# A change to a kernel

A Trainium2 kernel in raw Bass. Each change is traced through the code before it is run; then its result is given, and at the end why.

## The inputs

From the reference program:

~~~python
D_MODEL = 1024
BATCH = 1
SEQ = 1024
DEPTH = 1
DEC_BATCH = 1
DEC_SEQ = 512
PAST_LEN = 128
MIX_WIDTH = D_MODEL
HEAD_DIM = 64
D_FOURIER = MIX_WIDTH // 2
D_LRU = MIX_WIDTH - D_FOURIER
N_FOURIER_HEADS = D_FOURIER // HEAD_DIM
N_LRU_HEADS = D_LRU // HEAD_DIM
D_IN = D_FOURIER + 2 * D_LRU
CONV_WIDTH = 4
CONV_PAD_LEFT = 2
CONV_PAD_RIGHT = CONV_WIDTH - 1 - CONV_PAD_LEFT
LRU_C = 8.0
D_FF = 4 * D_MODEL
N_MOD = 6
EPS = 1e-6
kernel_name = "hybrid_fnet_rglru_adaln_encoder"
_drawn_inputs = setup_inputs
def setup_inputs(seed: int = 0) -> dict:
    key = jax.random.key(seed)
    ks = jax.random.split(key, 24)
    f32 = jnp.float32
    nrm = lambda k, shape, scale: (jax.random.normal(k, shape, f32) * scale).astype(f32)
    a0 = jax.random.uniform(ks[18], (DEPTH, 2, D_LRU), f32, 0.9, 0.999)
    return {
        "x_prompt": nrm(ks[0], (BATCH, SEQ, D_MODEL), 1.0),
        "x_sample": nrm(ks[1], (DEC_BATCH, DEC_SEQ, D_MODEL), 1.0),
        "c_prompt": nrm(ks[2], (BATCH, D_MODEL), 1.0),
        "c_sample": nrm(ks[3], (DEC_BATCH, D_MODEL), 1.0),
        "g_mix": 1.0 + nrm(ks[4], (DEPTH, D_MODEL), 0.02),
        "g_mlp": 1.0 + nrm(ks[5], (DEPTH, D_MODEL), 0.02),
        "w_mod": nrm(ks[6], (DEPTH, D_MODEL, N_MOD * D_MODEL), 0.5 * D_MODEL ** -0.5),
        "b_mod": nrm(ks[7], (DEPTH, N_MOD * D_MODEL), 0.02),
        "w_in": nrm(ks[8], (DEPTH, D_MODEL, D_IN), D_MODEL ** -0.5),
        "w_fourier": nrm(ks[9], (DEPTH, N_FOURIER_HEADS, HEAD_DIM, HEAD_DIM), HEAD_DIM ** -0.5),
        "conv_w": nrm(ks[10], (DEPTH, CONV_WIDTH, D_LRU), 0.5),
        "conv_b": nrm(ks[11], (DEPTH, D_LRU), 0.02),
        "w_rgate": nrm(ks[12], (DEPTH, 2, N_LRU_HEADS, HEAD_DIM, HEAD_DIM), HEAD_DIM ** -0.5),
        "b_rgate": nrm(ks[13], (DEPTH, 2, N_LRU_HEADS, HEAD_DIM), 0.02),
        "w_igate": nrm(ks[14], (DEPTH, 2, N_LRU_HEADS, HEAD_DIM, HEAD_DIM), HEAD_DIM ** -0.5),
        "b_igate": nrm(ks[15], (DEPTH, 2, N_LRU_HEADS, HEAD_DIM), 0.02),
        "lru_lambda": jnp.log(a0) - jnp.log1p(-a0),
        "w_out": nrm(ks[16], (DEPTH, MIX_WIDTH, D_MODEL), MIX_WIDTH ** -0.5),
        "w_ff1": nrm(ks[17], (DEPTH, D_MODEL, D_FF), D_MODEL ** -0.5),
        "w_ff2": nrm(ks[19], (DEPTH, D_FF, D_MODEL), D_FF ** -0.5),
        "g_final": 1.0 + nrm(ks[20], (D_MODEL,), 0.02),
    }
def setup_inputs(seed=0):
    import zlib
    import numpy as np
    out = dict(_drawn_inputs(seed))
    spreads = {}
    factors = {'g_mix': 8.0,
     'g_mlp': 18.057,
     'conv_b': 3.863,
     'b_rgate': 23.038,
     'b_igate': 8.0,
     'g_final': 8.049}
    for name, (base, spread) in spreads.items():
        noise = np.random.default_rng([zlib.crc32(name.encode()), seed]).standard_normal(out[name].shape)
        drawn = base * np.exp(spread * noise) if base else spread * noise
        out[name] = __import__('jax').numpy.asarray(drawn.astype(out[name].dtype))
    for name, factor in factors.items():
        out[name] = (out[name] * factor).astype(out[name].dtype)
    return out
~~~

## The kernel

This version passes the check below. Parts that the changes do not touch are left out, as marked.

~~~python
from contextlib import ExitStack
import numpy as np
import concourse.bass as bass
from concourse import mybir
F32 = mybir.dt.float32
F32R = mybir.dt.float32r
ALU = mybir.AluOpType
ACT = mybir.ActivationFunctionType
AX = mybir.AxisListType
P = 128
CH = 512
SEQS = (1024, 512)
OFFS = (0, 1024)
T = sum(SEQS)
NCH = T // CH
SEQ_OF = (0, 0, 1)
D = 1024
KD = D // P
DF = 512
FT = DF // P
# ... lines 21 to 27 left out
NMOD = 6
NTILE = 3 * FT
ORDER = (0, 2, 1)
QC = CH // 2
HTOK = T // 2
NPAIR = NB // 2
GF = 4
REST = 4
JOBS = [(0, 0, CH)] + [(p, 0, HTOK) for p in range(1, NPAIR)]
JOBS.insert(REST + 1, (0, CH, HTOK))
# ... lines 38 to 43 left out
NHID = 11
NSTEP = 7 * NPAIR // GF
SUM1, SUM2 = 4, 5
W2_PARTS = ((A11,), (A21, A22, A11), (A11, A21), (A22,), (A12,), (SUM1,), (A12, SUM2))
W2_ADDS = (0, 2, 1, 0, 0, 0, 1)
RAWS = 6
# ... lines 50 to 55 stand in the diff
         ((3, 0, CH),))
BANK_ORDER = (3, 4, 5, 0, 1, 2)
NU = len(BANK_ORDER)
UNITS_OF = (2, 3, 5, 6)
TILES = [FT + j // 2 if j % 2 == 0 else 2 * FT + j // 2 for j in range(2 * FT)] + list(range(FT))
PADL, PADR = 2, 1
UPAD = (0, PADL + SEQS[0] + PADR)
UPADW = UPAD[1] + PADL + SEQS[1] + PADR
QS = CH // 2
NE, TC = QS + 1, QS + 2
# ... lines 66 to 79 left out
SHIFT1, SCALE1, GATE1, SHIFT2, SCALE2, GATE2 = range(NMOD)
def build_encoder(nc, vec_d, xT_d, w_mod_d, w_mod1_d, w_in_d, w_gate_d, w_four_d, w_out_d, w_ff1_d, w_ff2_d,
# ... lines 82 to 86 left out
    at = {}
    def place(name, shape, dtype, offset):
        at[name] = offset
# ... lines 90 to 97 left out
    ident = fixed("ident", [P, P])
    dft_head = fixed("dft_head", [P, 2, P])
    c_silu = fixed("c_silu", [P, KD, 32])
    mod = fixed("mod", [P, NMOD, KD, 2])
# ... lines 102 to 109 left out
    rc_half = fixed("rc_half", [P, 6])
    A0 = cur[0]
    QT = 4 * T
# ... lines 113 to 124 left out
    rr = place("rr", [P, T], F32, X0)
    ii = place("ii", [P, T], F32, X0 + QT)
    aa = place("aa", [P, T], F32, X0 + 2 * QT)
    qq = place("qq", [P, T], F32, X0 + 3 * QT)
    uc_at = (X0 + 4 * QT,) * (FT - 1) + (W0 + HALF + (4 * UPADW + 511) // 512 * 512,)
    uc = [place(f"uc{f}", [P, T], F32, o) for f, o in enumerate(uc_at)]
    hf = place("hf", [P, T], F32, X0 + 5 * QT)
    uc_hi = place("uc_hi", [P, T], F32R, X0 + 6 * QT)
    uc_lo = place("uc_lo", [P, T], F32R, X0 + 7 * QT)
    yr = place("yr", [P, FT, T], F32, W0)
# ... lines 135 to 137 left out
    sp = place("sp", [P, 6, 2 * FT], F32, e0 + 64)
# ... lines 139 to 169 left out
    u_f = [place("u_f0", [P, T], F32, s0 + 10240), place("u_f1", [P, T], F32, W0 + HALF),
           place("u_f2", [P, T], F32, X0 + 6 * QT), place("u_f3", [P, T], F32, X0 + 7 * QT)]
    HT = T // 2
# ... lines 173 to 185 left out
    def table(tile, i, n):
        odd, t = divmod(i, 2)
        even = (TC, QS)[t]
        at = 2 * t * (TC + QS) + n * (even + QS) + odd * even
        return tile[:, at:at + (QS if odd else even)]
# ... lines 191 to 207 left out
    WO_ORDER = (0, 1, 2, 8, 9, 10, 3, 11, 6, 7, 12, 13, 4, 5, 14, 15)
# ... lines 209 to 275 left out
    x2 = place("x2", [P, KD, T], F32, W0)
# ... lines 277 to 280 left out
    fin_s = place("fin_s", [P, QC], F32, hin_at[1] + 6144)
# ... lines 282 to 286 left out
    ps = ctx.enter_context(nc.psum_tensor("bank", [P, 8 * CH], F32))
    bank = [ps[:, i * CH:(i + 1) * CH] for i in range(8)]
# ... lines 289 to 311 left out
    norm_bc = sem("norm_bc")
# ... lines 313 to 364 left out
    st_sum = [[sem(f"st_sum{i}_{g}") for g in range(GF)] for i in range(2)]
    hin_hi_done, hin_lo_done = sem("hin_hi_done"), sem("hin_lo_done")
    ff2_mm, ff2_evac = sem("ff2_mm"), sem("ff2_evac")
    fin_sqd, fin_added = sem("fin_sqd"), sem("fin_added")
    big_r, big_ps = sem("big_r"), sem("big_ps")
    small_sqd = sem("small_sqd")
    last_evac, small_r = sem("last_evac"), sem("small_r")
    scaled, y_done_p = sem("scaled"), sem("y_done_p")
    y_done = sem("y_done")
# ... lines 374 to 377 left out
    NN = NCH
# ... lines 379 to 425 left out
    def _(sp):
# ... lines 427 to 434 left out
        for h, s in enumerate((ld_x[0], ld_x0)):
            rows = xT_d[h * FT * P:(h + 1) * FT * P, 0:CH]
            sp.dma_start(x[:, 0, h * FT:(h + 1) * FT, :], rows.rearrange("(k p) n -> p k n", p=P)).then_inc(s, 16)
# ... lines 438 to 480 left out
        def load_wo(i):
# ... lines 482 to 485 left out
            half, d = divmod(WO_ORDER[i], KD)
            k0 = FT * (1 - half)
# ... lines 488 to 498 left out
        def load_w1(q, blocks):
            pair = JOBS[q][0]
            for b in blocks:
                half = b % 2
                src = w_ff1_d[(b // 2) * NPAIR + pair, :, half * FT * P:(half + 1) * FT * P]
# ... lines 504 to 513 left out
        def w2_freed(m):
            n = next(i for i in range(NSTEP) if first_load(i + 1) > m)
            j, g = divmod(n, GF)
            at = m - first_load(n)
            if j == 1 and at == 0:
                sp.wait_ge(w2_sum, sums_before(n) + 2)
                sp.wait_ge(st_sum[0][g], 16)
            elif at == 1:
# ... lines 522 to 526 left out
        def load_w2(n):
            j, g = divmod(n, GF)
            for at, b in enumerate(W2_PARTS[j]):
                m = first_load(n) + at
# ... lines 531 to 534 left out
                if b < SUM1:
                    tiles = slice((b % 2) * NPAIR + GF * g, (b % 2) * NPAIR + GF * (g + 1))
                    src = w_ff2_d[tiles, :, (b // 2) * CH:(b // 2 + 1) * CH].rearrange("t p n -> p t n")
                else:
                    sp.wait_ge(st_sum[b - SUM1][g], 16)
                    src = sum_d[b - SUM1, :, GF * g:GF * (g + 1)]
                sp.dma_start(w2_raw[m % RAWS][:], src).then_inc(ld_w2[m % RAWS], 16)
        def load_hin(n):
            j, g = divmod(n, GF)
            if n < 3:
                sp.wait_ge(ff1_mm, 7 * (NJ - 1) + (P5, P3, P6)[n] + 1)
            else:
                sp.wait_ge(ff2_mm, NU * (n - 2))
            sp.wait_ge(st_hid[j], 16 * (1 + max(q for q in range(NJ) if JOBS[q][0] // GF == g)))
            sp.dma_start(hin[n % 3][:], hid_d[j, :, GF * g:GF * (g + 1)]).then_inc(ld_hin[n % 3], 16)
# ... lines 550 to 552 left out
        def store_sums(n):
            g = n % GF
            for i in range(2):
                m = first_load(n) + 2 * i
                sp.wait_ge(w2_sum, sums_before(n) + i + 1)
                sp.dma_start(sum_d[i, :, GF * g:GF * (g + 1)], w2_raw[m % RAWS][:]).then_inc(st_sum[i][g], 16)
# ... lines 559 to 595 left out
        for dst, src in ((x2[:, :, 0:CH], x_mid[:, 0]), (x2[:, :, CH:HTOK], x_mid[:, 1, :, 0:QC]),
                         (x2[:, :, HTOK:HTOK + CH], x_mid[:, 2]), (x2[:, :, HTOK + CH:T], x_mid[:, 1, :, QC:CH])):
            sp.dma_start(dst, src).then_inc(ld_xmid, 16)
        for n in range(3, NSTEP):
            load_step(n)
            if (n - 1) // GF == 1:
                store_sums(n - 1)
        for q in range(4):
            sp.wait_ge(y_done, 2 * q + 2)
            sp.dma_start(rows_of(q, 0, HTOK), x2[:, 2 * q:2 * q + 2, 0:HTOK]).then_inc(st_y[q], 16)
        def store_big(d, e):
            rows = yT_d[d * P:e * P, 2 * CH:T].rearrange("(k p) n -> p k n", p=P)
            sp.dma_start(rows, x2[:, d:e, HTOK:HTOK + CH]).then_inc(st_big, 16)
        sp.wait_ge(y_done_p, 1)
        store_big(5, 6)
        sp.wait_ge(y_done, KD + 2)
        store_big(0, 2)
        sp.wait_ge(y_done_p, 3)
        store_big(6, 8)
        sp.wait_ge(y_done, KD + 4)
        store_big(2, 4)
        sp.wait_ge(y_done, KD + 5)
        store_big(4, 5)
        for q in (1, 3):
            if q == 3:
                sp.wait_ge(y_done_p, NPOOL + NSMALL)
            else:
                sp.wait_ge(y_done, KD + 6)
            sp.dma_start(rows_of(q, HTOK, 2 * CH), x2[:, 2 * q:2 * q + 2, HTOK + CH:T]).then_inc(st_y[q], 16)
        sp.wait_ge(st_big, 5 * 16)
        for q in range(4):
            sp.wait_ge(st_y[q], 32)
    @block.tensor
    def _(pe):
        def three(out, w_hi, w_lo, v_hi, v_lo, first, last):
# ... lines 631 to 646 left out
        def norm_spread(n):
            pe.wait_ge(rc_done, n + 1)
            for b in range(4):
                m = pe.matmul(norm_bank(n)[:, b * P:(b + 1) * P], rc[:, b:b + 1].to_broadcast([P, P]), ident[:],
                              start=True, stop=True)
            m.then_inc(norm_bc, 1)
# ... lines 653 to 691 left out
        def mod_transpose(r):
            pe.wait_ge(mod_rows, NQ + r)
            after(pe, gate_sig, (0, LRU_ALL // 2, LRU_ALL)[r] * 2 * NCH)
            for b in range(4):
                m = pe.transpose(bank[NBK][:, b * P:(b + 1) * P], mod_row[:, b * P:(b + 1) * P], ident[:])
# ... lines 697 to 705 left out
        def gates(g, gate):
# ... lines 707 to 712 left out
            for c in range(NCH):
                after(pe, gate_sig, (2 * g + gate - 1) * NCH + c + 1)
                cols = slice(c * CH, (c + 1) * CH)
# ... lines 716 to 761 left out
        def pq(f):
# ... lines 763 to 768 left out
            for i, parts in enumerate((((0, 0),), ((1, 0),), ((0, 1), (1, 1)))):
# ... lines 770 to 775 left out
                for t, s in parts:
                    for n in range(SEQS[s] // 2 // P):
                        cols = slice(HOFF[s] + n * P, HOFF[s] + (n + 1) * P)
# ... lines 779 to 788 left out
        def eo(f):
# ... lines 790 to 794 left out
            for t in range(2):
# ... lines 796 to 799 left out
                for n in range(2):
                    w = slice(n * P, (n + 1) * P)
                    three_more(even[:, t * QS:t * QS + (TC, QS)[t]], pq_hi[b][:, t, w], pq_lo[b][:, t, w],
                               table(tab_hi, t, n), table(tab_lo, t, n), t == 0 and n == 0, t == 1 and n == 1)
                for n in range(2):
                    w = slice((2 + n) * P, (3 + n) * P)
# ... lines 806 to 810 left out
            for t in range(2):
                for n in range(2):
                    w = slice((2 * t + n) * P, (2 * t + n + 1) * P)
# ... lines 814 to 816 left out
        def out_half(c, d, half, b, first, last):
            for kk in range(FT):
                k = FT * (1 - half) + kk
                q = half * KD + d
# ... lines 821 to 823 left out
        def out_first(d):
# ... lines 825 to 829 left out
            pe.wait_ge(wo_lo_done, WO_ORDER.index(d) + 1)
# ... lines 831 to 842 left out
        for d in range(KD):
            pe.wait_ge(wo_lo_done, WO_ORDER.index(KD + d) + 1)
# ... lines 845 to 863 left out
        def ff1_product(q, i):
# ... lines 865 to 887 left out
            for part in parts:
# ... lines 889 to 891 left out
                out = ps[:, buf + CH * part:buf + (CH, HTOK)[part]]
                for kk in range(FT):
                    w = slice(kk * P, (kk + 1) * P)
# ... lines 895 to 909 left out
        def fin_spread(h):
            pe.wait_ge(rstd_done, h + 1)
            for b in range(6):
                m = pe.matmul(ps[:, 6 * CH + b * P:6 * CH + (b + 1) * P], rc_half[:, b:b + 1].to_broadcast([P, P]),
                              ident[:], start=True, stop=True)
            m.then_inc(norm_bc, 1)
        def ff2_step(n):
            j, g = divmod(n, GF)
            pe.wait_ge(w2_lo_done, n + 1)
            pe.wait_ge(hin_lo_done, n + 1)
            for u, k in enumerate(BANK_ORDER):
# ... lines 921 to 924 left out
                elif g == 0:
                    pe.wait_ge(ff2_evac, NU * (j - 1) + u + 1)
                fresh = j in (0, 4, 5) and g == 0
                at = k * CH
                for i, (dd, o, size) in enumerate(BANKS[k]):
                    for t in range(GF):
# ... lines 931 to 947 stand in the diff
            ff2_step(n)
            if n == 21:
                fin_sum(0)
            elif n == 22:
                fin_spread(0)
        for n in (NSTEP - 2, NSTEP - 1):
            pe.wait_ge(w2_lo_done, n + 1)
            pe.wait_ge(hin_lo_done, n + 1)
            for k in LAST_ORDER[:4]:
                m = last_part(n, k, n == NSTEP - 1)
                if n == NSTEP - 1:
                    m.then_inc(ff2_mm, 1)
        last_part(NSTEP - 2, LAST_ORDER[4], False)
        pe.wait_ge(fin_added, 14)
# ... lines 962 to 969 stand in the diff
        for i in range(4):
            pe.wait_ge(small_sqd, i + 1)
            for b in range(2):
                m = pe.matmul(bank[7][:, b:b + 1], fin_b[:, i, b * P:(b + 1) * P], ones[:, 0:1],
# ... lines 974 to 984 stand in the diff
            c = chunk_of(n)
            if n < NN:
                act.wait_ge(ld_x0 if c == 0 and k >= FT else ld_x[c], 16)
            else:
                act.wait_ge(out_evac, (n - NN) * KD + k + 1)
            if shared(n):
# ... lines 991 to 1007 left out
        def split_win_hi(j):
# ... lines 1009 to 1017 left out
            act.activation(win_hi[win_of(j)][:].rearrange("p k m -> p (k m)"), raw[:], ACT.Copy
                           ).then_inc(win_hi_done, 1)
        def split_wg_hi(f):
# ... lines 1021 to 1023 left out
            act.activation(wg_hi[:].rearrange("p g m -> p (g m)"), wg_raw[:], ACT.Copy).then_inc(wg_hi_done, 1)
# ... lines 1025 to 1029 left out
        act.activation(rc_half[:, 0:1], eps[:], ACT.Sqrt)
        def mod_copy(n):
            act.wait_ge(mod_mm, n + 1 if n < NQ else mod_count((n - NQ + 2) * KD - 1))
            after(act, mod_tr, n)
            act.activation(mod_row[:], bank[MB][:], ACT.Copy).then_inc(mod_rows, 1)
        def front_hi(c, q):
            s = SEQ_OF[c]
            for k in (2 * q, 2 * q + 1):
                act.wait_ge(xn_done, scaled_count(c, k))
                act.activation(hi(c, k), x[:, c, k, :], ACT.Identity, bias=mod[:, SHIFT1, k, s:s + 1]
                               ).then_inc(hhi_done, 1)
        def copy_rstd(n):
            act.wait_ge(norm_bc, n + 1)
            act.activation(rstd_sb[n][:], norm_bank(n)[:], ACT.Copy).then_inc(rstd_copied, 1)
# ... lines 1044 to 1077 left out
        def evac_in(j):
            for c in range(NCH):
# ... lines 1080 to 1082 left out
                cols = slice(c * CH, (c + 1) * CH)
                if j < 2 * FT and j % 2 == 0:
                    s = SEQ_OF[c]
                    after(act, conv_done, j // 2)
                    o = UPAD[s] + PADL + c * CH - OFFS[s]
                    act.activation(u_pad[:, o:o + CH], src, ACT.Copy).then_inc(in_evac, 1)
                elif j < 2 * FT:
                    act.activation(yr[:, j // 2, cols], src, ACT.Gelu_apprx_tanh).then_inc(in_evac, 1)
                else:
# ... lines 1092 to 1098 left out
                    act.activation(u_f[f][:, cols], src, ACT.Copy).then_inc(in_evac, 1)
# ... lines 1100 to 1142 left out
        def fold_split_hi(f):
# ... lines 1144 to 1148 left out
            act.activation(fold_hi[f][:].rearrange("p t n -> p (t n)"),
                           fold[f][:].rearrange("p t n -> p (t n)"), ACT.Copy).then_inc(fold_hi_done, 1)
        def table_hi():
            act.wait_ge(ld_tab, 32)
            act.wait_ge(ld_sin, 32)
            for i in range(6):
                src, hi_part, _ = table_parts(i)
                act.activation(hi_part, src, ACT.Copy).then_inc(tab_hi_done, 1)
# ... lines 1157 to 1193 left out
        def edge_out():
            act.wait_ge(edge_mm, 1)
            src = bank[NBK][:, 0:2 * FT].rearrange("p (f e) -> p f e", e=2)
            for s in range(2):
                for sign in range(2):
                    m = act.activation(bias_e[:, :, s, sign], src[:, :, s], ACT.Copy,
                                       scale=SEQS[s] ** -0.5 * (1 - 2 * sign))
            m.then_inc(bias_done, 1)
        def copy_e(f):
            act.wait_ge(bias_done, 1)
            even, odd = (bank[i] for i in EO_BANKS[f % 2])
            for s in range(2):
# ... lines 1206 to 1211 left out
                if s == 0:
                    act.activation(e_odd[:], odd[:, 0:QS], ACT.Copy)
                edges = yf[:, 2, f, 0:QS + 1:QS] if s else yf[:, 0:2, f, 0]
                act.activation(edges, src[:, 0:NE:QS], ACT.Identity, bias=bias_e[:, f, s, 0:1]).then_inc(e_done, 1)
        def mix_split_hi(c):
            for f in range(FT):
                act.activation(hi_r[:, c, f, :], yr[:, f, c * CH:(c + 1) * CH], ACT.Copy).then_inc(mixr_hi, 1)
# ... lines 1219 to 1243 left out
        for c in range(NCH):
            for f in range(FT):
                act.activation(mix_hi_f[:, c, f, :], yf[:, c, f, :], ACT.Copy).then_inc(mixf_hi, 1)
            split_wo_hi(12 + c)
        split_wo_hi(15)
        def modulate(n, tiles=range(KD)):
            c = chunk_of(n)
            s = SEQ_OF[c]
            for k in tiles:
                m = n * KD + k
                act.wait_ge(xn_done, xn_count(n) + k + 1)
                act.activation((h2_f, h2_r)[k // FT][:, c, k % FT, :], n_t[k % 2][:], ACT.Identity,
                               bias=mod[:, SHIFT2, k, s:s + 1]).then_inc(hhi_done, 1)
        def token_hi(i, part):
# ... lines 1258 to 1262 left out
            act.activation(v_hi, v, ACT.Copy).then_inc(op_hi, 1)
        def split_w1_hi(q, i):
# ... lines 1265 to 1276 left out
            act.activation(w1_hi[o % 4][:], src[:], ACT.Copy).then_inc(w1_hi_done, 1)
        def ff1_out(q, i, j, step):
# ... lines 1279 to 1284 left out
            act.activation(hid_tile(j, q)[:, c0:c1], ps[:, buf + c0:buf + c1], ACT.Relu if i == P4 else ACT.Copy
# ... lines 1286 to 1320 left out
        def split_w2_hi(n):
# ... lines 1322 to 1324 left out
            else:
                act.wait_ge(ff2_mm, NU * (n - 1))
            if W2_ADDS[n // GF]:
# ... lines 1328 to 1330 left out
            m += 2 if n // GF == 1 else 0
            act.activation(w2_hi[n % 2][:], w2_raw[m % RAWS][:], ACT.Copy).then_inc(w2_hi_done, 1)
        def split_hin_hi(n):
# ... lines 1334 to 1339 left out
            else:
                act.wait_ge(ff2_mm, NU * (n - 2))
            act.activation(hin_hi[n % 3][:], hin[n % 3][:], ACT.Copy).then_inc(hin_hi_done, 1)
        def fin_square(h, e):
            d = FT * (1 - e // 4) + DD[e % 4]
            j = (3, 4, 5, 6)[2 * h + e // 4]
            act.wait_ge(ff2_evac, NU * j + (e - 3 if h and e > 3 else UNITS_OF[e % 4]))
# ... lines 1347 to 1349 left out
                act.wait_ge(fin_added, 7 * h + e - 2)
            elif h > 0:
                act.wait_ge(fin_added, 7)
            size = CH if h and e > 3 else HTOK
            act.activation((fin_acc if e == 0 else fin_sq[e % 2])[:, 0:size], x2[:, d, h * HTOK:h * HTOK + size],
                           ACT.Square).then_inc(fin_sqd, 1)
# ... lines 1356 to 1368 stand in the diff
            act.wait_ge(norm_mm, 2 * NN + h + 1)
            after(act, rstd_done, h)
            act.activation(sd_half[:], bank[6][:, 0:6], ACT.Sqrt, bias=eps[:], scale=1.0 / D).then_inc(sd_done, 1)
        ff1_out(0, P1, S_B11, T1)
        split_w1_hi(0, P7)
        root(2 * NN - 1)
# ... lines 1375 to 1423 left out
        for n in range(NSTEP):
            if n + 1 < NSTEP - 1:
# ... lines 1426 to 1432 left out
            elif n == 25:
# ... lines 1434 to 1438 left out
                for d in range(KD - NPOOL, KD):
                    act.wait_ge(fin_sqd, KD + 4)
                    act.activation(x2[:, d, HTOK:HTOK + CH], x2[:, d, HTOK:HTOK + CH], ACT.Identity,
                                   scale=vec[:, V_GFIN + d:V_GFIN + d + 1]).then_inc(scaled, 1)
                for d in (6, 7, 4, 5):
                    scale_small(d)
# ... lines 1445 to 1449 left out
        act.activation(bank[6][:], fin_r[:], ACT.Copy).then_inc(big_ps, 1)
        for u in range(2):
            for i in range(2):
                small_square(u, i)
            if u == 0:
                for d in (2, 3):
# ... lines 1456 to 1465 stand in the diff
        own = [0]
        def mark(ins):
            own[0] += 1
            ins.then_inc(dve_own, 1)
            return own[0]
        def chain(ins):
# ... lines 1472 to 1474 left out
        def add_square(n, k):
            after(dve, sq_added, adds_v(n) + k - 1)
            dve.wait_ge(sq_done, n * KD + k + 1)
            dve.tensor_tensor(n_acc[:], n_acc[:], n_sq[k % 2][:], ALU.add).then_inc(sq_added, 1)
        def rstd(n):
            dve.wait_ge(sd_done, n + 1)
            after(dve, norm_bc, n)
            dve.reciprocal(rc[:], sd[:]).then_inc(rc_done, 1)
        def amplitude(dst, g, scale):
            for s in range(2):
                m = dve.scalar_tensor_tensor(dst[:, :, s], mod[:, scale, :, s], 1.0, vec[:, g:g + KD], ALU.add,
                                             ALU.mult)
            m.then_inc(amp_set, 1)
        def mod_columns(r):
# ... lines 1489 to 1491 left out
            dst = mod[:, 2 * r:2 * r + 2, :, :].rearrange("p i (h b) s -> p i h b s", h=2)
            for s in range(2):
                for i in range(2):
                    m = dve.tensor_tensor(dst[:, i, :, :, s], src[:, i, :, :, s], bm[:, i], ALU.add)
# ... lines 1496 to 1499 left out
        dve.tensor_reduce(pick[:], ident[:].rearrange("p (g r) -> p r g", g=4)[:, 0:2, :], AX.X, ALU.add)
        lam = vec[:, V_LAM:V_LAM + 2 * FT]
        chain(dve.tensor_scalar(sp[:, 2, :], lam, -1.0, None, ALU.mult))
# ... lines 1503 to 1505 left out
        for s in range(2):
            m = dve.tensor_tensor(c_silu[:, :, s], vec[:, V_C + s * KD:V_C + (s + 1) * KD],
                                  c_sig[:, s * KD:(s + 1) * KD], ALU.mult)
        m.then_inc(vec_dve, 1)
        def mod_quarter_columns(q):
            dve.wait_ge(mod_tr, q + 1)
            tiles = slice(2 * q, 2 * q + 2)
            src = bank[NBK][:, 0:8].rearrange("p (i k s) -> p i k s", i=2, k=2)
            bm = vec[:, V_BMOD:V_BMOD + 2 * KD].rearrange("p (i k) -> p i k", i=2)
            for s in range(2):
                m = dve.tensor_tensor(mod[:, 0:2, tiles, s], src[:, :, :, s], bm[:, :, tiles], ALU.add)
            m.then_inc(mod_cols, 1)
            dve.wait_ge(mod_cols, q + 1)
            for s in range(2):
                m = dve.scalar_tensor_tensor(amp1[:, tiles, s], mod[:, SCALE1, tiles, s], 1.0,
                                             vec[:, V_GMIX + 2 * q:V_GMIX + 2 * q + 2], ALU.add, ALU.mult)
# ... lines 1522 to 1528 left out
        def front_scale(c, q):
            s = SEQ_OF[c]
# ... lines 1531 to 1534 left out
            for k in (2 * q, 2 * q + 1):
                dve.scalar_tensor_tensor(x[:, c, k, :], x[:, c, k, :], amp1[:, k, s:s + 1], rstd_sb[c][:],
                                         ALU.mult, ALU.mult).then_inc(xn_done, 1)
        def front_lo(c, q):
            s = SEQ_OF[c]
            i = 2 * part_at[c, q]
            for k in (2 * q, 2 * q + 1):
                dve.wait_ge(hhi_done, i + k % 2 + 1)
                dve.scalar_tensor_tensor(lo(c, k), x[:, c, k, :], mod[:, SHIFT1, k, s:s + 1], hi(c, k),
                                         ALU.add, ALU.subtract).then_inc(hlo_done, 1)
        def add_squares(n, steps=range(KD - 1)):
            sq = squares(n)
            for i in steps:
# ... lines 1548 to 1552 left out
                dve.tensor_tensor(sq[:, a, :], sq[:, a, :], sq[:, b, :], ALU.add).then_inc(sq_added, 1)
# ... lines 1554 to 1591 left out
        chain(dve.tensor_scalar(sp[:, 3, :], sp[:, 1, :], 2.0, None, ALU.add))
        chain(dve.reciprocal(sp[:, 4, :], sp[:, 3, :]))
        chain(dve.tensor_tensor(sp[:, 3, :], sp[:, 1, :], sp[:, 4, :], ALU.mult))
        chain(dve.tensor_tensor(sp[:, 4, :], sp[:, 3, :], sp[:, 3, :], ALU.mult))
        chain(dve.tensor_scalar(sp[:, 5, :], sp[:, 4, :], 1.0 / 19, None, ALU.mult))
        for odd in range(17, 2, -2):
            chain(dve.scalar_tensor_tensor(sp[:, 5, :], sp[:, 5, :], 1.0 / odd, sp[:, 4, :], ALU.add, ALU.mult))
        chain(dve.scalar_tensor_tensor(sp[:, 5, :], sp[:, 5, :], 1.0, sp[:, 3, :], ALU.add, ALU.mult))
        chain(dve.tensor_scalar(sp[:, 2, :], sp[:, 2, :], 0.0, None, ALU.max))
        chain(dve.scalar_tensor_tensor(sp[:, 5, :], sp[:, 5, :], 2.0, sp[:, 2, :], ALU.mult, ALU.add))
        dve.tensor_scalar(decay[:, 0, :], sp[:, 5, :], -LRU_C, None, ALU.mult)
        dve.tensor_scalar(decay[:, 1, :], sp[:, 5, :], LRU_C, None, ALU.mult).then_inc(vec_dve, 1)
        def conv(f):
# ... lines 1605 to 1609 left out
            for t in range(4):
                for s in range(2):
                    src = u_pad[:, UPAD[s] + t:UPAD[s] + t + SEQS[s]]
                    dst = uc[f][:, OFFS[s]:OFFS[s] + SEQS[s]]
                    if t == 0:
                        m = dve.tensor_scalar(dst, src, w[0], b, ALU.mult, ALU.add)
                    else:
                        m = dve.scalar_tensor_tensor(dst, src, w[t], dst, ALU.mult, ALU.add)
# ... lines 1618 to 1622 left out
        def lru_input(g):
            dve.wait_ge(gate_sig, 2 * NCH * (g + 1))
            dve.tensor_tensor(ii[:], ii[:], uc[g // 2][:], ALU.mult).then_inc(lru_ix, 1)
# ... lines 1626 to 1630 left out
        def lru_group(g):
# ... lines 1632 to 1641 left out
            if d == 1:
# ... lines 1643 to 1645 left out
                dve.tensor_tensor(yr[:, f, :], yr[:, f, :], hf[:], ALU.mult).then_inc(lru_done, 1)
# ... lines 1647 to 1681 left out
        def make_fold(f):
# ... lines 1683 to 1687 left out
            near, far = slice(3 * QS, 4 * QS), slice(5 * QS, 4 * QS, -1)
# ... lines 1689 to 1697 left out
            even = mark(dve.tensor_tensor(v[:, QS:2 * QS], v[:, near], v[:, far], ALU.subtract))
# ... lines 1699 to 1711 left out
        def pq_split_lo(f):
            b = f % 2
            for i in range(3):
                dve.wait_ge(pq_hi_done, 3 * f + i + 1)
                dve.scalar_tensor_tensor(pq_lo[b][:, i, :], bank[PQ_BANKS[f][i]][:], SEQS[0 if i < 2 else 1] ** -0.5,
                                         pq_hi[b][:, i, :], ALU.mult, ALU.subtract).then_inc(pq_lo_done, 1)
        def unfold(f):
            even, odd = (bank[i] for i in EO_BANKS[f % 2])
            for s in range(2):
                dve.wait_ge(e_done, 2 * f + s + 1)
                if s == 0:
# ... lines 1723 to 1727 left out
                    dve.tensor_tensor(yf[:, 1, f, CH - 1:0:-2], e, o, ALU.add).then_inc(eo_done, 1)
                else:
                    e, o = e_even[1][:, 1:QS], bank[5][:, NE:CH]
                    dve.tensor_tensor(yf[:, 2, f, 1:QS], e, o, ALU.subtract)
                    dve.tensor_tensor(yf[:, 2, f, CH - 1:QS:-1], e, o, ALU.add).then_inc(eo_done, 1)
# ... lines 1733 to 1737 left out
        def table_lo():
            chain(dve.tensor_reduce(alt[:], ident[:].rearrange("p (n t) -> p t n", t=2), AX.X, ALU.add))
            for n in range(2):
                at = n * (TC + QS) + QS
# ... lines 1742 to 1776 left out
        def norm_apply(n, tiles=range(KD)):
            c = chunk_of(n)
            s = SEQ_OF[c]
            dve.wait_ge(norm_bc, n + 1)
            for k in tiles:
                if k >= 2:
                    dve.wait_ge(hhi_done, n * KD + k - 1)
                dve.scalar_tensor_tensor(n_t[k % 2][:], x[:, c, k, :], amp2[:, k, s:s + 1], norm_bank(n)[:],
                                         ALU.mult, ALU.mult).then_inc(xn_done, 1)
# ... lines 1786 to 1802 left out
        def token_lo(i, part):
            v, v_hi, v_lo = token_operand(i, part)
            dve.wait_ge(op_hi, hi_count(i, part))
            at = SUM_AT[part]
            dve.wait_ge(op_sum, 4 * part + {P1: 1, P5: 2, P6: at[P4], P2: at[P4], P7: at[P7], P3: at[P7], P4: at[P4]}[i])
            dve.tensor_tensor(v_lo, v, v_hi, ALU.subtract).then_inc(op_lo[i], 1)
        for i in range(NCH):
            c = ORDER[i]
            s = SEQ_OF[c]
            dve.wait_ge(ld_x[c], 32)
            for d in range(KD):
# ... lines 1814 to 1818 left out
                dve.scalar_tensor_tensor(x[:, c, d, :], bank[b][:], mod[:, GATE1, d, s:s + 1], x[:, c, d, :],
                                         ALU.mult, ALU.add).then_inc(out_evac, 1)
# ... lines 1821 to 1840 left out
        def hid_out(q, step):
            _, c0, c1 = JOBS[q]
            cols = slice(c0, c1)
# ... lines 1844 to 1846 left out
            slot, at = [hid_tile(j, q) for j in range(7)], NHID * q
            if step == U2:
                dve.wait_ge(ff1_copy, 4 * q + 2)
                dve.wait_ge(ff1_mm, 7 * q + P5 + 1)
                m = dve.tensor_tensor(slot[S_T3][:, cols], out_of(1), slot[S_T3][:, cols], ALU.add)
            elif step == C11:
                dve.wait_ge(ff1_copy, 4 * q + 1)
                dve.wait_ge(ff1_mm, 7 * q + P2 + 1)
                m = dve.tensor_tensor(slot[S_B11][:, cols], out_of(2 - own), slot[S_B11][:, cols], ALU.add)
            elif step == C22:
                dve.wait_ge(ff1_copy, 4 * q + 3)
                m = dve.tensor_tensor(slot[S_B22][:, cols], out_of(1), slot[S_B22][:, cols], ALU.add)
            elif step == C12:
                dve.wait_ge(ff1_mm, 7 * q + P3 + 1)
                dve.wait_ge(hid_step, at + U2)
                m = dve.tensor_tensor(slot[S_T3][:, cols], out_of(3), slot[S_T3][:, cols], ALU.add)
            elif step in (B11, B22, B12):
                t = slot[{B11: S_B11, B22: S_B22, B12: S_T3}[step]][:, cols]
                dve.wait_ge(hid_step, at + step - 1)
                m = dve.scalar_tensor_tensor(t, t, 0.0, t, ALU.max, ALU.mult)
            elif step == T1:
                dve.wait_ge(hid_step, at + B12)
# ... lines 1869 to 1872 left out
            elif step == T3:
                dve.wait_ge(hid_step, at + T1)
# ... lines 1875 to 1880 left out
            else:
                dve.wait_ge(hid_step, at + T2)
# ... lines 1883 to 1899 left out
        def w2_add(n):
            j = n // GF
            m = first_load(n)
            raw = [w2_raw[(m + at) % RAWS][:] for at in range(len(W2_PARTS[j]))]
            for at in range(len(W2_PARTS[j])):
                if W2_ADDS[j]:
                    dve.wait_ge(ld_w2[(m + at) % RAWS], loaded(m + at))
            if j == 1:
                dve.tensor_tensor(raw[0], raw[0], raw[1], ALU.add).then_inc(w2_sum, 1)
# ... lines 1909 to 1916 left out
                              hin_hi[n % 3][:].rearrange("p t n -> p (t n)"), ALU.subtract).then_inc(hin_lo_done, 1)
        def ff2_out(j, u):
            rows, half = W2_OUT[j]
            dve.wait_ge(ff2_mm, NU * (GF * j + GF - (2 if j == 6 else 1)) + u + 1)
            if j == 0 and u == 0:
                dve.wait_ge(ld_xmid, 64)
# ... lines 1923 to 1928 stand in the diff
                m = dve.scalar_tensor_tensor(x2[:, d, c], ps[:, at:at + size], mod[:, GATE2, d, s:s + 1],
                                             x2[:, d, c], ALU.mult, ALU.add)
                if j == 6 and u == 5 and at == k * CH:
# ... lines 1932 to 1937 stand in the diff
            size = CH if h and e > 3 else HTOK
            dve.tensor_tensor(fin_acc[:, 0:size], fin_acc[:, 0:size], fin_sq[e % 2][:, 0:size], ALU.add
                              ).then_inc(fin_added, 1)
        def fin_rstd(h):
            dve.wait_ge(sd_done, 2 * NN + h + 1)
            after(dve, norm_bc, (2 * NN + h) * h)
            dve.reciprocal(rc_half[:], sd_half[:]).then_inc(rstd_done, 1)
        def final(tiles, a, b, factor):
            for d in tiles:
                v = x2[:, d, a:b]
                dve.scalar_tensor_tensor(v, v, vec[:, V_GFIN + d:V_GFIN + d + 1], factor, ALU.mult, ALU.mult
                                         ).then_inc(y_done, 1)
        def final_first(tiles):
            dve.wait_ge(norm_bc, 2 * NN + 1)
            final(tiles, 0, HTOK, ps[:, 6 * CH:6 * CH + HTOK])
        def final_big(tiles):
            dve.wait_ge(big_ps, 1)
# ... lines 1955 to 1965 stand in the diff
        token_lo(P3, 0)
        norm_apply(2 * NN - 1, range(4))
        token_lo(P4, 0)
        norm_apply(2 * NN - 1, range(4, KD))
        hid_out(0, U2)
        hid_out(0, C11)
# ... lines 1972 to 1999 left out
        for n in range(NSTEP):
            j, g = divmod(n, GF)
            if g == 0 and j > 0:
                ff2_out(j - 1, NU - 1)
            if n + 1 < NSTEP - 1:
                w2_add(n + 1)
                if n + 2 == NSTEP - 1:
                    w2_add(n + 2)
                hin_split_lo(n + 1)
                if n + 2 == NSTEP - 1:
                    hin_split_lo(n + 2)
            if g == GF - 1 and j < 6:
                for u in range(NU - 1):
# ... lines 2013 to 2019 left out
            elif n == 22:
                fin_rstd(0)
            elif n == 23:
                final_first(range(3))
            elif n == 24:
                final_first(range(3, KD))
# ... lines 2026 to 2031 stand in the diff
        ff2_out(6, 2)
        fin_add(1, 5)
        ff2_out(6, 3)
        fin_add(1, 6)
        fin_add(1, 7)
        dve.wait_ge(sd_done, 2 * NN + 2)
        dve.reciprocal(fin_r[:], fin_diag[:, 0:CH]).then_inc(big_r, 1)
        ff2_out(6, 4)
        final_big(range(KD - NPOOL))
        ff2_out(6, 5)
        dve.wait_ge(sd_done, 2 * NN + 3)
        dve.reciprocal(rc_half[:, 0:2], sd_half[:, 0:2]).then_inc(rstd_done, 1)
        final_small()
    @block.gpsimd
    def _(pool):
# ... lines 2047 to 2049 left out
        pool.memset(ident[:], 0.0).then_inc(pool_own, 1)
        pool.wait_ge(pool_own, 1)
        pool.affine_select(out=ident[:], in_=ident[:], compare_op=ALU.not_equal, fill=1.0, base=0,
# ... lines 2053 to 2085 left out
        def w1_add(q, i):
# ... lines 2087 to 2092 left out
            if i == P5:
# ... lines 2094 to 2097 left out
                m = pool.tensor_tensor(w1_s[o % 4][:], w1_raw[A21][:], w1_block(A22, q)[:], ALU.add)
# ... lines 2099 to 2120 left out
        def w2_split_lo(n):
            m = first_load(n) + (2 if n // GF == 1 else 0)
# ... lines 2123 to 2148 left out
        for n in range(NSTEP):
            w2_split_lo(n)
        pool.wait_ge(big_r, 1)
        for i in range(NPOOL):
            d = KD - NPOOL + i
            pool.wait_ge(scaled, i + 1)
            pool.tensor_tensor(x2[:, d, HTOK:HTOK + CH], x2[:, d, HTOK:HTOK + CH], fin_r[:], ALU.mult
                               ).then_inc(y_done_p, 1)
        pool.wait_ge(small_r, 1)
        for i in range(NSMALL):
            d = KD - NSMALL + i
            pool.wait_ge(scaled, NPOOL + i + 1)
            pool.tensor_tensor(x2[:, d, HTOK + CH:T], x2[:, d, HTOK + CH:T], fin_s[:], ALU.mult).then_inc(y_done_p, 1)
    ctx.close()
def kernel(**inputs):
    import concourse.bacc as bacc
    from concourse.bass_utils import run_bass_kernel_spmd as run
    a = {k: np.asarray(v) for k, v in inputs.items()}
    def columns(v):
        return np.ascontiguousarray(np.asarray(v).reshape(-1, P).T)
    vec = np.concatenate([columns(v) for v in (
        a["c_prompt"], a["c_sample"], a["b_mod"], a["g_mix"], a["g_mlp"], a["g_final"], a["conv_w"],
# ... lines 2171 to 2177 left out
    xT = np.concatenate([a["x_prompt"][0].T, a["x_sample"][0].T], axis=1)
# ... lines 2179 to 2203 left out
    args["yT_d"] = nc.dram_tensor("out_yT", (D, T), F32, kind="ExternalOutput").ap()
# ... lines 2205 to 2207 left out
    return (np.ascontiguousarray(yT[:, :SEQS[0]].T)[None], np.ascontiguousarray(yT[:, SEQS[0]:].T)[None])
~~~

## The check

Each version is built for the chip and then run in the instruction-level simulator with its race detector on. The run must end, and the outputs must be finite and agree with the reference within bounds. A version can fail by a data race, a semaphore race, a deadlock, NaN or inf, wrong values, a read of memory that it has not written, or a refusal by the build. The simulator fills memory that was never written with NaN and refuses most reads of bytes that still belong to an earlier tile.

## Change 1, to the kernel above

~~~diff
--- before.py
+++ after.py
@@ -50,6 +50,7 @@
 W2_OUT = ((0, 0), (0, 1), (1, 1), (1, 0), (0, 0), (1, 1), (0, 1))
 DD = (2, 3, 0, 1)
 LAST_ORDER = (3, 5, 0, 2, 4, 1)
+LATE_BANK = LAST_ORDER[0]
 NPOOL, NSMALL = 3, 2
 SUM_AT = ({P5: 1, P6: 2, P7: 3, P4: 4}, {P5: 1, P6: 2, P4: 3, P7: 4})
 BANKS = (((0, 0, CH),), ((0, CH, QC), (1, CH, QC)), ((1, 0, CH),), ((2, 0, CH),), ((2, CH, QC), (3, CH, QC)),
@@ -931,17 +932,18 @@
                         w = slice(dd * P, (dd + 1) * P)
                         m = three_more(ps[:, at:at + size], w2_hi[n % 2][:, t, w], w2_lo[n % 2][:, t, w],
                                        hin_hi[n % 3][:, t, o:o + size], hin_lo[n % 3][:, t, o:o + size],
-                                       fresh and t == 0 and i == 0, g == GF - 1 and t == GF - 1)
+                                       fresh and t == 0 and i == 0,
+                                       (g == GF - 1 or n == NSTEP - 3 and (k, i) == (1, 1)) and t == GF - 1)
                     at += size
                 m.then_inc(ff2_mm, 1)
-        def last_part(n, k, only):
-            at = k * CH
-            for dd, o, size in BANKS[k]:
+        def last_part(n, k, only, units=None, at=None):
+            at = k * CH if at is None else at * CH
+            for dd, o, size in units or BANKS[k]:
                 for t in range(GF):
                     w = slice(dd * P, (dd + 1) * P)
                     m = three_more(ps[:, at:at + size], w2_hi[n % 2][:, t, w], w2_lo[n % 2][:, t, w],
                                    hin_hi[n % 3][:, t, o:o + size], hin_lo[n % 3][:, t, o:o + size],
-                                   False, only and t == GF - 1)
+                                   at == LATE_BANK * CH and n == NSTEP - 2 and t == 0, only and t == GF - 1)
                 at += size
             return m
         for n in range(NSTEP - 2):
@@ -962,8 +964,13 @@
         pe.wait_ge(y_done, KD)
         pe.matmul(bank[6][:], ones[:], fin_acc[:, 0:CH], start=True, stop=True).then_inc(norm_mm, 1)
         last_part(NSTEP - 1, LAST_ORDER[4], True).then_inc(ff2_mm, 1)
-        last_part(NSTEP - 2, LAST_ORDER[5], False)
-        last_part(NSTEP - 1, LAST_ORDER[5], True).then_inc(ff2_mm, 1)
+        near, late = BANKS[LAST_ORDER[5]][:1], BANKS[LAST_ORDER[5]][1:]
+        pe.wait_ge(last_evac, 1)
+        last_part(NSTEP - 2, LAST_ORDER[5], False, near)
+        last_part(NSTEP - 1, LAST_ORDER[5], True, near).then_inc(ff2_mm, 1)
+        pe.wait_ge(ff2_evac, NU * 6 + 1)
+        last_part(NSTEP - 2, LAST_ORDER[5], False, late, LATE_BANK)
+        last_part(NSTEP - 1, LAST_ORDER[5], True, late, LATE_BANK).then_inc(ff2_mm, 1)
         for b in range(2):
             pe.matmul(bank[7][:, b:b + 1], fin_acc[:, CH + b * P:CH + (b + 1) * P], ones[:, 0:1],
                       start=(b == 0), stop=False, skip_group_check=True)
@@ -974,11 +981,10 @@
                               start=False, stop=(i == 3), skip_group_check=True)
         m.then_inc(norm_mm, 1)
         pe.wait_ge(rstd_done, 2)
-        for k in (7, 3):
-            for b in range(2):
-                m = pe.matmul(bank[k][:, b * P:(b + 1) * P], rc_half[:, b:b + 1].to_broadcast([P, P]), ident[:],
-                              start=True, stop=True)
-            m.then_inc(norm_bc, 1)
+        for b in range(2):
+            m = pe.matmul(bank[7][:, b * P:(b + 1) * P], rc_half[:, b:b + 1].to_broadcast([P, P]), ident[:],
+                          start=True, stop=True)
+        m.then_inc(norm_bc, 1)
     @block.scalar
     def _(act):
         def square(n, k):
@@ -1356,13 +1362,13 @@
         def small_square(u, i):
             d = DD[2 * u] + i
             if u == 1 and i == 0:
-                act.wait_ge(last_evac, 1)
+                act.wait_ge(last_evac, 2)
             else:
                 act.wait_ge(ff2_evac, NU * 6 + 5 + u)
             act.activation(fin_b[:, 2 * u + i], x2[:, d, HTOK + CH:T], ACT.Square).then_inc(small_sqd, 1)
         def scale_small(d):
             if d < 4:
-                act.wait_ge(small_sqd, 2)
+                act.wait_ge(small_sqd, 2 if d > 1 else 4)
             act.activation(x2[:, d, HTOK + CH:T], x2[:, d, HTOK + CH:T], ACT.Identity,
                            scale=vec[:, V_GFIN + d:V_GFIN + d + 1]).then_inc(scaled, 1)
         def fin_root(h):
@@ -1456,10 +1462,12 @@
                     scale_small(d)
         act.wait_ge(norm_mm, 2 * NN + 3)
         act.activation(sd_half[:, 0:2], bank[7][:, 0:2], ACT.Sqrt, bias=eps[:], scale=1.0 / D).then_inc(sd_done, 1)
-        act.wait_ge(norm_bc, 2 * NN + 3)
-        act.activation(fin_s[:], bank[3][:, 0:QC], ACT.Copy).then_inc(small_r, 1)
+        for d in range(2):
+            scale_small(d)
+        act.wait_ge(norm_bc, 2 * NN + 2)
+        act.activation(fin_s[:], bank[7][:, 0:QC], ACT.Copy).then_inc(small_r, 1)
         for q in (2, 0):
-            act.wait_ge(y_done, KD + 5 + (1 if q else 3))
+            act.wait_ge(y_done, KD + 5 + (2 if q else 3))
             act.dma_start(rows_of(q, HTOK, 2 * CH), x2[:, 2 * q:2 * q + 2, HTOK + CH:T]).then_inc(st_y[q], 16)
     @block.vector
     def _(dve):
@@ -1923,6 +1931,10 @@
             k = (LAST_ORDER if j == 6 else BANK_ORDER)[u]
             at = k * CH
             for dd, o, size in BANKS[k]:
+                if j == 6 and u == 5 and at > k * CH:
+                    at = LATE_BANK * CH
+                    dve.wait_ge(ff2_mm, NU * (GF * j + GF - 1) + 1)
+                    dve.wait_ge(last_evac, 1)
                 d = FT * rows + dd
                 c = slice(half * HTOK + o, half * HTOK + o + size)
                 s = SEQ_OF[2] if half and o == 0 else SEQ_OF[0]
@@ -1932,6 +1944,14 @@
                     m.then_inc(last_evac, 1)
                 at += size
             m.then_inc(ff2_evac, 1)
+        def late_out():
+            rows, half = W2_OUT[6]
+            k = LAST_ORDER[5]
+            dd, o, size = BANKS[k][1]
+            d, c = FT * rows + dd, slice(half * HTOK + o, half * HTOK + o + size)
+            dve.wait_ge(ff2_mm, NU * (NSTEP - 3) + BANK_ORDER.index(k) + 1)
+            dve.scalar_tensor_tensor(x2[:, d, c], bank[k][:, CH - size:CH], mod[:, GATE2, d, SEQ_OF[0]:SEQ_OF[0] + 1],
+                                     x2[:, d, c], ALU.mult, ALU.add).then_inc(last_evac, 1)
         def fin_add(h, e):
             after(dve, fin_added, 7 * h + e - 1)
             dve.wait_ge(fin_sqd, KD * h + e + 1)
@@ -1955,11 +1975,11 @@
             final(tiles, HTOK, HTOK + CH, bank[6][:])
         def final_small():
             dve.wait_ge(norm_bc, 2 * NN + 2)
-            r = bank[7][:, 0:QC].unsqueeze(1).to_broadcast([P, 4, QC])
-            dve.wait_ge(scaled, NPOOL + 6)
-            v = x2[:, 2:6, HTOK + CH:T]
-            dve.tensor_tensor(v, v, r, ALU.mult).then_inc(y_done, 1)
-            final(range(2), HTOK + CH, T, bank[7][:, 0:QC])
+            r = bank[7][:, 0:QC].unsqueeze(1).to_broadcast([P, 2, QC])
+            for d in (2, 4, 0):
+                dve.wait_ge(scaled, NPOOL + (6 if d else 8))
+                v = x2[:, d:d + 2, HTOK + CH:T]
+                dve.tensor_tensor(v, v, r, ALU.mult).then_inc(y_done, 1)
         token_lo(P2, 0)
         token_lo(P7, 0)
         rstd(2 * NN - 1)
@@ -2026,6 +2046,7 @@
             elif n == 25:
                 for e in range(1, 4):
                     fin_add(1, e)
+        late_out()
         ff2_out(6, 0)
         ff2_out(6, 1)
         fin_add(1, 4)
~~~

### Trace

1. Hunks in order.
- Constants: `LATE_BANK = LAST_ORDER[0]` = 3.
- `ff2_step`: one more case gives stop, at n = NSTEP-3 for (k, i) = (1, 1).
- `last_part`: gains `units` and `at`; its start argument changes from False to a condition on `at`, `n` and `t`.
- PE tail: bank 1's last unit list is split into `near` and `late`, with new waits on `last_evac` and `ff2_evac`; `late` goes to bank 3.
- PE broadcast: bank 7 only, one `norm_bc` increment instead of two.
- ACT `small_square` and `scale_small`: wait values change.
- ACT tail: scales tiles 0 and 1, copies `fin_s` from bank 7 rather than bank 3; the store wait for q = 2 rises.
- DVE `ff2_out`: the second unit of u = 5 reads bank 3.
- DVE `late_out`: new, reads bank 1 columns 256:512, updates x2 tile 1, increments `last_evac`.
- DVE `final_small`: three pairwise multiplies.
- DVE schedule: `late_out()` before `ff2_out(6, 0)`.

2. Constants. n = 25 has its own branch next to the tail and W2_PARTS has seven entries. `ff2_out` waits for `NU * (GF * j + GF - 2) + u + 1` at j = 6, that is 6·26 + u + 1. With seven j of GF = 4 steps, NSTEP = 28, so NSTEP-3, -2 and -1 are 25, 26 and 27, all in j = 6 (g = 1, 2, 3). The six units have `LAST_ORDER = (3, 5, 0, 2, 4, 1)` and BANK_ORDER (3, 4, 5, 0, 1, 2). BANKS[1] holds dd 0 and dd 1 at tokens 512:768; BANKS[3] is ((2, 0, CH),).

3. `ff2_mm` values. Steps 0 to 25 give 156. The four banks 3, 5, 0, 2 at n = 27 give 157 to 160, bank 4 gives 161, `near` 162, `late` 163. `late_out` waits 6·25 + 4 + 1 = 155, which is bank 1 of step 25. `ff2_out(6, 5)` waits 162 for near and 6·27 + 1 = 163 for late. These all match.

4. Does `late_out` collide with TensorE in bank 1? Between 155 and `pe.wait_ge(last_evac, 1)`, PE writes bank 2 (step 25), then 3, 5, 0, 2, 4, and bank 6. Bank 1 is touched again only after that wait. The new stop at (1, 1) is the last bank 1 write before the read. No collision here.

5. Is bank 3 free when `late` starts? `pe.wait_ge(ff2_evac, NU * 6 + 1)` is 37; the first six j give 36, so 37 is `ff2_out(6, 0)`, the evacuation of bank 3. It is free.

6. Is `late` split correctly in value? Bank 1's second half through step 25 is added to x2 tile 1 by `late_out`. Steps 26 and 27 must then form a fresh sum in bank 3, so the first matmul at n = 26, t = 0 needs start. The condition `at == LATE_BANK * CH and n == NSTEP - 2 and t == 0` gives it: at = 3·512 = 1536. For `late` the result is right: fresh start, then t = 1..3 and n = 27 accumulate.

7. Is that condition true on any other call? The loop `for k in LAST_ORDER[:4]` calls `last_part(n, k, n == NSTEP - 1)` with `at=None`. Its first trip is n = 26, k = 3. There `at = k * CH if at is None else at * CH` makes at = 1536, equal to `LATE_BANK * CH`. n is NSTEP-2, and t = 0 is the first t. The start argument is therefore True for the ordinary bank 3 unit (2, 0, CH). In the old code that argument was the literal False.

8. What does bank 3 hold at that point? In `ff2_step`, `fresh = j in (0, 4, 5) and g == 0`, so for j = 6 nothing starts afresh: bank 3 carries j = 5's total plus steps 24 and 25. Is it evacuated for j = 6 earlier? The evacuation for j = 5 adds that total to rows 1, and `ff2_out(6, 0)` must add the same total plus all four steps of j = 6 to rows 0, half 1. It waits for 157, after n = 27. No `late_out` covers bank 3.

9. Follow the start. The Trainium skill's PSUM page says that a matmul with `first_mm` clears the written bits of the whole bank in its quadrants and overwrites its outputs. The unit is 512 columns wide, so at n = 26, t = 0 the whole of bank 3 is replaced. The sum over all of j = 5 and over steps 24 and 25 is lost; only steps 26 and 27 survive. The body of `three_more` is left out, but `ff2_step` passes its start condition in the same argument position.

10. Reach of the loss. `ff2_out(6, 0)` has rows 0, half 1, dd 2, so x2[:, 2, 768:1280], the 512 sample tokens, gets a truncated feed-forward product. That tile also enters the final RMS sum, so every feature of the sample output shifts somewhat. No later code restores it. The lost terms are most of a sum over the hidden width, scaled by a g_mlp of about 18, far above rounding. Numbers stay finite.

11. Tail counts. `last_evac`: `late_out` makes 1, the near unit (`at == k * CH`) makes 2; its second unit has at = 1536, not 512, so no third. ACT's `last_evac` 2 means tile 0 is done; tile 1 is squared at `ff2_evac` 42. `scaled` reaches 3 + 6 = 9 after tiles 2 and 3, and 11 after 0 and 1, matching NPOOL + 6 and + 8. `y_done` goes 8, 13, then 14 (tiles 2, 3), 15 (4, 5), 16 (0, 1); the stores wait 14, 15, 16. `norm_bc` ends at 8, and both readers wait for 8.

12. Any deadlock? PE's near waits on `late_out`, which needs only 155; `late` needs 37, reached from 157. DVE's 163 needs only DVE work that comes before DVE's wait for it. ACT's tiles 0 and 1 follow `small_sqd` 4, which precedes the `norm_mm` wait. No cycle appears.

13. Bank 7. ACT's `fin_s` copy waits for `norm_bc` 8, and `final_small` waits for the same 8 with `scaled` 9 already met. Both then read bank 7, columns 0:256, with nothing ordering them; the removed second broadcast gave ACT bank 3. The PSUM page counts ScalarE and VectorE reads of one bank and quadrant together as a collision. This depends on timing and on whether the detector treats two reads as a conflict, which the Trainium skill does not say.

14. Forecast. The start flag on bank 3 at n = 26 acts on every schedule and drops most of a product. The two reads of bank 7 are a possible second fault. The run should end with finite but wrong sample outputs, worst in feature tile 2.

Verdict before the run: it gives wrong values (chance of passing: 3 in 100).

### Result

The version failed with a data race.

~~~text
PsumBankConflict: PSUM bank conflict (core 0): DVE READ(bank) and the earlier Activation READ(bank) both use PSUM bank 7, partitions 0-31, and nothing orders them: the earlier instruction is Activation instruction #659 and engine DVE is only synchronized with Activation instructions through #656.
Prior Instruction I-11340 : ACT Activation wait:S[norm_bc]>=8 out=[dt.float32@fin_s_255_set:[[256, 128], [1, 256]]] in=[dt.float32@bank_set+3584:[[4096, 128], [1, 256]], 0, 1, 0] func=ActivationFunctionType.Copy  update:S[small_r]++1
Current Instruction I-12956 : DVE TensorTensor wait:S[scaled]>=9 out=[dt.float32@x2_249_set+4352:[[12288, 128], [1536, 2], [1, 256]]] in=[dt.float32@x2_249_set+4352:[[12288, 128], [1536, 2], [1, 256]], dt.float32@bank_set+3584:[[4096, 128], [0, 2], [1, 256]]] op=AluOpType.mult  update:S[y_done]++1
~~~

## Trying a fix

Step 13: Activation's `fin_s` copy (norm_bc>=8) and DVE's `final_small` multiply (scaled>=9) read bank 7 unordered. DVE needs a wait on `small_r`, keeping the single broadcast. Steps 7 to 9 hold too: bank 3's ordinary unit must not start afresh, so only calls with `units` may.

~~~diff
--- before.py
+++ after.py
@@ -944,5 +944,6 @@
                     m = three_more(ps[:, at:at + size], w2_hi[n % 2][:, t, w], w2_lo[n % 2][:, t, w],
                                    hin_hi[n % 3][:, t, o:o + size], hin_lo[n % 3][:, t, o:o + size],
-                                   at == LATE_BANK * CH and n == NSTEP - 2 and t == 0, only and t == GF - 1)
+                                   units is not None and at == LATE_BANK * CH and n == NSTEP - 2 and t == 0,
+                                   only and t == GF - 1)
                 at += size
             return m
@@ -1976,4 +1977,5 @@
         def final_small():
             dve.wait_ge(norm_bc, 2 * NN + 2)
+            dve.wait_ge(small_r, 1)
             r = bank[7][:, 0:QC].unsqueeze(1).to_broadcast([P, 2, QC])
             for d in (2, 4, 0):
~~~

`small_r` rises when the copy completes, so all three DVE multiplies come after it. The copy needs `small_sqd` 4, `norm_mm` and `norm_bc` 8, none of which waits for `final_small`, so no cycle forms. With `units` required, bank 3 keeps its total at step 26, while `late` still starts afresh; `near` has another offset. Left-out lines and the split of bank 1's accumulation in the simulator remain the risk. Chance of passing: 88 in 100.

The patched version passed the check.

The pass confirms that both hunks together satisfy the check; the patched version was not run on a chip. No run tested the `small_r` wait alone, so the wrong values of step 10 were never seen. The `small_r` wait cures the conflict by placing ACT's copy before DVE's three multiplies. A second broadcast into bank 3, read by ACT after a wait for a second `norm_bc` increment, should also serve by the printed code.

## Why change 1 failed

The rule that decides the case is the Trainium skill's PSUM rule: two engines must not use one bank and quadrant unordered, read against read included. In the kernel before the change, `for k in (7, 3)` gave each reader its own bank, with ACT waiting for the second `norm_bc` increment.

A chip would be harmed when the reads overlap, as is likely since one increment releases both: the page measured ScalarE and VectorE reads of one bank raising `PSUM_COLLISION`, mostly with wrong data.

The trace in hindsight. Step 13 found the pair but left it as something that "depends on timing and on whether the detector treats two reads as a conflict". The check names a race detector, and the page that step 13 cites calls two reads of one bank and quadrant a collision. Step 13 had itself shown that no wait lies between the two reads, so a detector of ordering needs no particular timing. Step 14 then ranked it "a possible second fault". It also did not ask which failure would be met first: a detected conflict stops the run before outputs are compared. Its sentence "The run should end with finite but wrong sample outputs" was therefore wrong about this run, and so was the verdict.

Steps 7 to 9 hold up by the printed code, with the body of `three_more` left out, but the wrong values of step 10 were not shown by a run, since the race ended the first one.

To carry over. When a change brings accesses of two engines, reads included, into the same quadrant of one PSUM bank, check that a wait orders them. If none does, rank the bank conflict above wrong values that only the final comparison would reveal.
